# Shorter inverse-root-mean-square chain, folded softmax scaling, and split final stores

A Trainium2 kernel in Tile, reviewed for correctness before it was run.

## The reference

~~~python
import jax, jax.numpy as jnp
from jax import lax
import numpy as np
D_MODEL = 2048
BATCH = 1
SEQ = 256
DEPTH = 2
PLE_DIM = 256
POOL_EXPAND = 2
E_POOL = POOL_EXPAND * D_MODEL
POOL_WINDOWS = (2, 4, 8, 16)
N_POOL_GROUPS = len(POOL_WINDOWS)
G_POOL = E_POOL // N_POOL_GROUPS
N_HEADS = D_MODEL // 128
Q_RANK = 512
KV_RANK = 512
NOPE_DIM = 128
ROPE_DIM = 64
V_DIM = 128
QK_DIM = NOPE_DIM + ROPE_DIM
E_MLA = N_HEADS * V_DIM
ROPE_THETA = 10000.0
Q_BLOCK = 128
SM_SCALE = QK_DIM ** -0.5
NEG_INF = -1e30
EPS = 1e-6
N_POOL_LAYERS = (DEPTH + 1) // 2
N_MLA_LAYERS = DEPTH // 2
MLA_IN_DIM = Q_RANK + KV_RANK + ROPE_DIM + E_MLA
kernel_name = "hybrid_pool_mla_sandwich_ple"
def rms_norm(x, g):
    xf = x.astype(jnp.float32)
    y = xf * lax.rsqrt(jnp.mean(xf * xf, axis=-1, keepdims=True) + EPS)
    return (y * g.astype(jnp.float32)).astype(x.dtype)
def rope(x, cos, sin):
    x1, x2 = jnp.split(x.astype(jnp.float32), 2, axis=-1)
    out = jnp.concatenate([x1 * cos - x2 * sin, x2 * cos + x1 * sin], axis=-1)
    return out.astype(x.dtype)
def pool_mixer(xn, w_in, w_group, scale, w_out):
    B, S, _ = xn.shape
    z = xn @ w_in
    u, g = jnp.split(z, 2, axis=-1)
    uf = u.astype(jnp.float32)
    csum = jnp.concatenate([jnp.zeros((B, 1, E_POOL), jnp.float32), jnp.cumsum(uf, axis=1)], axis=1)
    t = jnp.arange(S)
    pooled = []
    for j, w in enumerate(POOL_WINDOWS):
        sl = slice(j * G_POOL, (j + 1) * G_POOL)
        c = csum[:, :, sl]
        lagged = jnp.concatenate([jnp.zeros((B, w - 1, G_POOL), jnp.float32), c[:, :S - w + 1]], axis=1)
        count = jnp.minimum(t + 1, w).astype(jnp.float32)[None, :, None]
        pooled.append((c[:, 1:] - lagged) / count - uf[:, :, sl])
    pooled = jnp.stack(pooled, axis=2).astype(xn.dtype)
    mixed = jnp.einsum('bsgc,gcd->bsgd', pooled, w_group).reshape(B, S, E_POOL)
    return (mixed * scale * jax.nn.silu(g)) @ w_out
def causal_block_attention(q, k, v):
    B, S, H, Dq = q.shape
    nb = S // Q_BLOCK
    qb = q.reshape(B, nb, Q_BLOCK, H, Dq).transpose(1, 0, 2, 3, 4)
    kpos = jnp.arange(S)
    def one_block(args):
        qi, blk = args
        qpos = blk * Q_BLOCK + jnp.arange(Q_BLOCK)
        s = jnp.einsum('bqhd,bkhd->bhqk', qi, k, preferred_element_type=jnp.float32) * SM_SCALE
        s = jnp.where(kpos[None, :] <= qpos[:, None], s, NEG_INF)
        pr = jax.nn.softmax(s, axis=-1).astype(v.dtype)
        return jnp.einsum('bhqk,bkhd->bqhd', pr, v)
    out = lax.map(one_block, (qb, jnp.arange(nb)))
    return out.transpose(1, 0, 2, 3, 4).reshape(B, S, H, V_DIM)
def mla_mixer(xn, cos, sin, w_in, q_norm, w_uq, kv_norm, w_ukv, w_out):
    B, S, _ = xn.shape
    z = xn @ w_in
    q_lat = z[..., :Q_RANK]
    kv_lat = z[..., Q_RANK:Q_RANK + KV_RANK]
    k_pe = z[..., Q_RANK + KV_RANK:Q_RANK + KV_RANK + ROPE_DIM]
    g = z[..., Q_RANK + KV_RANK + ROPE_DIM:]
    q = (rms_norm(q_lat, q_norm) @ w_uq).reshape(B, S, N_HEADS, QK_DIM)
    kv = (rms_norm(kv_lat, kv_norm) @ w_ukv).reshape(B, S, N_HEADS, NOPE_DIM + V_DIM)
    q_nope, q_pe = q[..., :NOPE_DIM], q[..., NOPE_DIM:]
    k_nope, v = kv[..., :NOPE_DIM], kv[..., NOPE_DIM:]
    q_pe = rope(q_pe, cos[:, :, None, :], sin[:, :, None, :])
    k_pe = rope(k_pe, cos, sin)
    q = jnp.concatenate([q_nope, q_pe], axis=-1)
    k = jnp.concatenate([k_nope, jnp.broadcast_to(k_pe[:, :, None, :], (B, S, N_HEADS, ROPE_DIM))], axis=-1)
    o = causal_block_attention(q, k, v).reshape(B, S, E_MLA)
    return (o * jax.nn.silu(g)) @ w_out
def setup_inputs(seed: int = 0) -> dict:
    key = jax.random.key(seed)
    ks = jax.random.split(key, 24)
    f32 = jnp.float32
    def nrm(k, shape, fan_in):
        return jax.random.normal(k, shape, f32) * (fan_in ** -0.5)
    def gain(k, shape):
        return 1.0 + 0.02 * jax.random.normal(k, shape, f32)
    offs = jax.random.randint(ks[2], (BATCH, 1), 0, 1024, dtype=jnp.int32)
    positions = offs + jnp.arange(SEQ, dtype=jnp.int32)[None, :]
    return {
        "x": jax.random.normal(ks[0], (BATCH, SEQ, D_MODEL), f32),
        "p": jax.random.normal(ks[1], (DEPTH, BATCH, SEQ, PLE_DIM), f32),
        "positions": positions,
        "pre_norm": gain(ks[3], (DEPTH, D_MODEL)),
        "post_norm": gain(ks[4], (DEPTH, D_MODEL)),
        "pool_w_in": nrm(ks[5], (N_POOL_LAYERS, D_MODEL, 2 * E_POOL), D_MODEL),
        "pool_w_group": nrm(ks[6], (N_POOL_LAYERS, N_POOL_GROUPS, G_POOL, G_POOL), G_POOL),
        "pool_scale": gain(ks[7], (N_POOL_LAYERS, E_POOL)),
        "pool_w_out": nrm(ks[8], (N_POOL_LAYERS, E_POOL, D_MODEL), E_POOL),
        "mla_w_in": nrm(ks[9], (N_MLA_LAYERS, D_MODEL, MLA_IN_DIM), D_MODEL),
        "mla_q_norm": gain(ks[10], (N_MLA_LAYERS, Q_RANK)),
        "mla_w_uq": nrm(ks[11], (N_MLA_LAYERS, Q_RANK, N_HEADS * QK_DIM), Q_RANK),
        "mla_kv_norm": gain(ks[12], (N_MLA_LAYERS, KV_RANK)),
        "mla_w_ukv": nrm(ks[13], (N_MLA_LAYERS, KV_RANK, N_HEADS * (NOPE_DIM + V_DIM)), KV_RANK),
        "mla_w_out": nrm(ks[14], (N_MLA_LAYERS, E_MLA, D_MODEL), E_MLA),
        "ple_norm": gain(ks[15], (DEPTH, D_MODEL)),
        "ple_w_gate": nrm(ks[16], (DEPTH, D_MODEL, D_MODEL), D_MODEL),
        "ple_w_proj": nrm(ks[17], (DEPTH, PLE_DIM, D_MODEL), PLE_DIM),
    }
def reference(x, p, positions, pre_norm, post_norm, pool_w_in, pool_w_group, pool_scale, pool_w_out,
              mla_w_in, mla_q_norm, mla_w_uq, mla_kv_norm, mla_w_ukv, mla_w_out,
              ple_norm, ple_w_gate, ple_w_proj):
    inv_freq = ROPE_THETA ** (-jnp.arange(0, ROPE_DIM, 2, dtype=jnp.float32) / ROPE_DIM)
    ang = positions.astype(jnp.float32)[..., None] * inv_freq
    cos, sin = jnp.cos(ang), jnp.sin(ang)
    h = x
    for i in range(DEPTH):
        xn = rms_norm(h, pre_norm[i])
        j = i // 2
        if i % 2 == 0:
            out = pool_mixer(xn, pool_w_in[j], pool_w_group[j], pool_scale[j], pool_w_out[j])
        else:
            out = mla_mixer(xn, cos, sin, mla_w_in[j], mla_q_norm[j], mla_w_uq[j],
                            mla_kv_norm[j], mla_w_ukv[j], mla_w_out[j])
        h = h + rms_norm(out, post_norm[i])
        gate = jax.nn.sigmoid(rms_norm(h, ple_norm[i]) @ ple_w_gate[i])
        h = h + (p[i] @ ple_w_proj[i]) * gate
    return h
_drawn_inputs = setup_inputs
def setup_inputs(seed=0):
    import zlib
    import numpy as np
    out = dict(_drawn_inputs(seed))
    spreads = {}
    factors = {'post_norm': 2.795,
     'pool_scale': 3.28,
     'mla_q_norm': 5.408,
     'mla_kv_norm': 4.137,
     'ple_norm': 22.946}
    for name, (base, spread) in spreads.items():
        noise = np.random.default_rng([zlib.crc32(name.encode()), seed]).standard_normal(out[name].shape)
        drawn = base * np.exp(spread * noise) if base else spread * noise
        out[name] = __import__('jax').numpy.asarray(drawn.astype(out[name].dtype))
    for name, factor in factors.items():
        out[name] = (out[name] * factor).astype(out[name].dtype)
    return out
~~~

## The kernel before

This version passed the check below.

~~~python
from contextlib import ExitStack
import numpy as np
import concourse.bass as bass
import concourse.tile as tile
from concourse import mybir
from concourse._compat import with_exitstack
F32 = mybir.dt.float32
F32R = mybir.dt.float32r
I32 = mybir.dt.int32
AF = mybir.ActivationFunctionType
ALU = mybir.AluOpType
AX = mybir.AxisListType
P = 128
D = 2048
T = 256
KD = D // P
E = 4096
GW = 1024
WINDOWS = (2, 4, 8, 16)
PLE = 256
H = 16
RQ = 512
RKV = 512
ROPE = 64
NOPE = 128
VD = 128
SM_SCALE = float((NOPE + ROPE) ** -0.5)
NEG = -1e30
EPS = 1e-6
THETA = 10000.0
PAD = 16
CH = 8
SLOTS = 52
N_TILES = 3248
KO_POOL = 4
RUN = 16
KO_GATE = 5
N_FREE = 2
KO_LAT = 5
KO_OUT = 5
TWO_PI = 6.283185307179586
C1 = 6.28125
C2 = 0.0019350051879882812
C3 = TWO_PI - C1 - C2
MAGIC = 12582912.0
V_PRE = (0, 80)
V_POST = (16, 96)
V_PLE = (32, 112)
V_SCALE = 48
V_Q = 128
V_KV = 132
NV = 136
K_INV = 0
K_SGN = 1
K_EDGE = (2, 3, 6, 13)
K_ZERO = 28
K_MASK = K_ZERO + P
K_ID = K_MASK + P
NK = K_ID + P
def _matrices(inp):
    mi = inp["mla_w_in"][0]
    kpe = mi[:, RQ + RKV : RQ + RKV + ROPE]
    uq = inp["mla_w_uq"][0].reshape(RQ, H, NOPE + ROPE)
    ukv = inp["mla_w_ukv"][0].reshape(RKV, H, NOPE + VD)
    w = {
        "pool_in": inp["pool_w_in"][0],
        "lat": mi[:, : RQ + RKV],
        "kpe": np.concatenate([kpe, kpe], 1),
        "mla_g": mi[:, RQ + RKV + ROPE :],
        "q_pe": uq[:, :, NOPE:].reshape(RQ, H * ROPE),
        "q_no": uq[:, :, :NOPE].reshape(RQ, H * NOPE),
        "k_no": ukv[:, :, :NOPE].reshape(RKV, H * NOPE),
        "v": ukv[:, :, NOPE:].reshape(RKV, H * VD),
        "out0": inp["pool_w_out"][0],
        "out1": inp["mla_w_out"][0],
    }
    for g in range(4):
        w[f"mix{g}"] = inp["pool_w_group"][0, g]
    for layer in range(2):
        w[f"proj{layer}"] = inp["ple_w_proj"][layer]
        w[f"gate{layer}"] = inp["ple_w_gate"][layer]
    return w
def _pack(inp, order):
    w = _matrices(inp)
    out = np.empty((N_TILES // CH, P, CH * P), np.float32)
    for i, (name, k, m) in enumerate(order):
        c, j = divmod(i, CH)
        out[c, :, j * P : (j + 1) * P] = w[name][k * P : (k + 1) * P, m * P : (m + 1) * P]
    return out
def _consts():
    c = np.zeros((P, NK), np.float32)
    inv = (THETA ** (-np.arange(0, ROPE, 2, dtype=np.float64) / ROPE)).astype(np.float32)
    c[:, K_INV] = np.tile(inv, 4)
    c[:, K_SGN] = np.tile(np.repeat(np.float32([-1.0, 1.0]), 32), 2)
    for w, at in zip(WINDOWS, K_EDGE):
        c[:, at : at + w - 1] = (w / np.arange(1, w, dtype=np.float64)).astype(np.float32)
    c[:, K_ID : K_ID + P] = np.eye(P, dtype=np.float32)
    q, k = np.arange(P)[:, None], np.arange(P)[None, :]
    c[:, K_MASK : K_MASK + P] = np.where(k <= q, 0.0, NEG).astype(np.float32)
    return c
@with_exitstack
def tile_trunk(ctx: ExitStack, tc: tile.TileContext, ws, xp, pp, pos, vec, cst, outT):
    nc = tc.nc
    n_chunks = ws.shape[0]
    one = ctx.enter_context(tc.tile_pool(name="one", bufs=1))
    wp = ctx.enter_context(tc.tile_pool(name="wp", bufs=1))
    ap = ctx.enter_context(tc.tile_pool(name="ap", bufs=1))
    psp = ctx.enter_context(tc.tile_pool(name="psp", bufs=8, space=bass.MemoryType.PSUM))
    uid = [0]
    def nm(s):
        uid[0] += 1
        return f"{s}_{uid[0]}"
    class InOrder:
        def __init__(self, engine, on):
            self.engine, self.on = engine, on
        def __getattr__(self, op):
            def emit(*a, **k):
                i = getattr(self.engine, op)(*a, **k)
                if self.on:
                    tc.keep_in_program_order(i)
            return emit
    pe, act, dve = InOrder(nc.tensor, True), InOrder(nc.scalar, False), InOrder(nc.vector, False)
    def in_order(on):
        act.on = dve.on = on
    def act_tile(dt=F32R):
        return ap.tile([P, 2 * T], dt, tag="act", name=nm("act"), bufs=SLOTS)
    halves = {}
    def f_tile(kind):
        t = halves.pop(kind, None)
        if t is not None:
            return t[:, T:]
        t = halves[kind] = act_tile(F32)
        return t[:, :T]
    def own_tile(tag, bufs):
        return ap.tile([P, T], F32, tag=tag, name=nm(tag), bufs=bufs)
    def tmp_tile():
        return own_tile("tmp", 6)
    def ps_tile():
        return psp.tile([P, 2 * T], F32, tag="ps", name=nm("ps"))
    class Weights:
        AHEAD_LOAD = 8
        AHEAD_SPLIT = 6
        def __init__(self):
            self.order = []
            self.raw, self.hl = {}, {}
            self.loaded = self.cut_to = 0
            self.rate = 2
        def load(self):
            c = self.loaded
            self.loaded += 1
            t = self.raw[c] = wp.tile([P, CH * P], F32, tag="raw", name=nm("raw"), bufs=4)
            for r in self.pieces(c):
                nc.sync.dma_start(t[:, r], ws[c][:, r])
        def cut(self):
            c = self.cut_to
            self.cut_to += 1
            hl = self.hl[c] = wp.tile([P, 2, CH * P], F32R, tag="hl", name=nm("hl"), bufs=8)
            for r in self.pieces(c):
                act.copy(hl[:, 0, r], self.raw[c][:, r])
            self.finish(c - 1)
        def finish(self, c):
            t = self.raw.pop(c, None)
            if t is not None:
                hl = self.hl[c]
                for r in self.pieces(c):
                    dve.tensor_tensor(hl[:, 1, r], t[:, r], hl[:, 0, r].bitcast(F32), ALU.subtract)
        def pieces(self, c):
            n = 2 if c < 2 else 1
            s = CH * P // n
            return [slice(i * s, (i + 1) * s) for i in range(n)]
        def run_ahead(self, n):
            c = len(self.order) // CH
            for _ in range(n):
                if self.cut_to < min(n_chunks, c + min(self.AHEAD_SPLIT, c) + 1):
                    self.cut()
        def take(self, *tiles):
            c, j = divmod(len(self.order), CH)
            n = len(tiles)
            assert j + n <= CH
            if j == 0:
                self.hl.pop(c - 1, None)
                while self.loaded < min(n_chunks, c + self.AHEAD_LOAD + 1):
                    self.load()
                while self.cut_to <= c:
                    self.cut()
                self.finish(c)
                self.run_ahead(self.rate)
            self.order += tiles
            r = slice(j * P, (j + n) * P)
            return self.hl[c][:, 0, r], self.hl[c][:, 1, r]
    W = Weights()
    vs = one.tile([P, NV], F32, name="vs")
    cs = one.tile([P, NK], F32, name="cs")
    ident = cs[:, K_ID : K_ID + P]
    ones = one.tile([P, P], F32, name="ones")
    nc.gpsimd.memset(ones, 1.0)
    mean_d = one.tile([P, 1], F32, name="mean_d")
    nc.gpsimd.memset(mean_d, 1.0 / D)
    mean_r = one.tile([P, 1], F32, name="mean_r")
    nc.gpsimd.memset(mean_r, 1.0 / RQ)
    def col(i):
        return vs[:, i : i + 1]
    def split(src, gain=None):
        t = act_tile()
        if gain is None:
            act.copy(t[:, :T], src)
            dve.tensor_tensor(t[:, T:], src, t[:, :T].bitcast(F32), ALU.subtract)
        else:
            act.activation(t[:, :T], src, AF.Copy, scale=gain)
            dve.scalar_tensor_tensor(
                t[:, T:], src, gain, t[:, :T].bitcast(F32), ALU.mult, ALU.subtract
            )
        return t
    wide = [False]
    def burst(steps, between=None):
        steps = [(ps, x, W.take(w), first, last) for ps, x, w, first, last in steps]
        wide[0] |= any(first for _, _, _, first, _ in steps)
        for i in range(2):
            for ps, x, (hi, lo), first, last in steps:
                start, stop = first and i == 0, last and i == 1
                if wide[0]:
                    pe.matmul(ps, hi, x, start=start, stop=stop)
                else:
                    pe.matmul(ps[:, :T], lo, x[:, :T], start=start, stop=stop)
            if i == 0:
                wide[0] = not wide[0]
                if between:
                    between()
    def linear(xs, name, m, between=None):
        ps = ps_tile()
        n = len(xs)
        for a in range(0, n, RUN):
            burst(
                [(ps, xs[k], (name, k, m), k == 0, k == n - 1) for k in range(a, min(n, a + RUN))],
                between if a + RUN >= n else None,
            )
        return ps
    def mm_short(ps, x, w, first, last):
        hi, lo = W.take(w)
        wide[0] = False
        pe.matmul(ps, hi, x[:, :T], start=first, stop=False)
        pe.matmul(ps, hi, x[:, T:], start=False, stop=False)
        pe.matmul(ps, lo, x[:, :T], start=False, stop=last)
    def linear_short(xs, name, m, halfway=None):
        ps = ps_tile()[:, :T]
        for k, x in enumerate(xs):
            if k == len(xs) // 2 and halfway:
                halfway()
            mm_short(ps, x, (name, k, m), k == 0, k == len(xs) - 1)
        return ps
    def outer_step(pss, x, name, k, n):
        burst([(ps, x, (name, k, m), k == 0, k == n - 1) for m, ps in enumerate(pss)])
    def whole(ps, out):
        t = tmp_tile()
        act.copy(t, ps[:, T:])
        dve.tensor_tensor(out, ps[:, :T], t, ALU.add)
        return out
    def add_square(acc, t, first):
        if first:
            act.activation(acc, t, AF.Square)
        else:
            s = tmp_tile()
            act.activation(s, t, AF.Square)
            dve.tensor_tensor(acc, acc, s, ALU.add)
    def rstd_steps(groups, mean):
        n = 2 * len(groups)
        def small(dt=F32):
            return ap.tile([P, 4], dt, tag="small", name=nm("small"), bufs=8)[:, :n]
        ps = ps_tile()
        for g, accs in enumerate(groups):
            for b in range(2):
                c = 2 * g + b
                pe.matmul(ps[:, c : c + 1], accs[0][:, b * P : (b + 1) * P], mean, start=True, stop=True)
        m = small()
        dve.tensor_scalar(m, ps[:, :n], EPS, None, ALU.add)
        y = small(I32)
        dve.tensor_scalar(y, m.bitcast(I32), -0.5, 1597463007.0, ALU.mult, ALU.add)
        y = y.bitcast(F32)
        for _ in range(3):
            t, u, z = small(), small(), small()
            dve.tensor_tensor(t, y, y, ALU.mult)
            dve.scalar_tensor_tensor(u, t, -0.5, m, ALU.mult, ALU.mult)
            dve.scalar_tensor_tensor(z, u, 1.5, y, ALU.add, ALU.mult)
            y = z
        yield None
        ps = ps_tile()
        rs = []
        for g in range(len(groups)):
            for b in range(2):
                c = 2 * g + b
                o = g * T + b * P
                pe.transpose(ps[:, o : o + P], y[:, c : c + 1].to_broadcast([P, P]), ident)
        for g in range(len(groups)):
            r = own_tile("rstd", 3)
            act.copy(r, ps[:, g * T : (g + 1) * T])
            rs.append(r)
        yield rs
    in_order(True)
    W.rate = 0
    early = one.tile([P, 1], F32, name="early")
    act.activation(early, mean_d, AF.Copy, scale=mean_r)
    x_t = []
    def load_x(queue, j):
        t = act_tile(F32)
        x_t.extend([t[:, :T], t[:, T:]])
        queue.dma_start(t, xp[:, 2 * j : 2 * j + 2, :])
    t = act_tile(F32)
    x_t += [t[:, :T], t[:, T:]]
    nc.sync.dma_start(t[:, :T], xp[:, 0, :])
    nc.sync.dma_start(vs, vec)
    W.load()
    nc.sync.dma_start(t[:, T:], xp[:, 1, :])
    for j in range(1, 4):
        load_x(nc.sync, j)
        W.load()
    u_buf = [one.tile([P, PAD + T], F32, name=f"u{i}") for i in range(2)]
    for t in u_buf:
        nc.gpsimd.memset(t[:, :PAD], 0.0)
    n_u = [0]
    def pooled(ps, rs, g):
        w = WINDOWS[g]
        u = u_buf[n_u[0] % len(u_buf)]
        n_u[0] += 1
        t = whole(ps, tmp_tile())
        dve.tensor_tensor(u[:, PAD:], t, rs, ALU.mult)
        s, n = u, PAD + T
        step = 1
        while step < w:
            z = ap.tile([P, PAD + T], F32, tag="win", name=nm("win"), bufs=2)
            lo = 2 * step - 1
            dve.tensor_tensor(z[:, lo:], s[:, lo:], s[:, lo - step : n - step], ALU.add)
            s = z
            step *= 2
        e = K_EDGE[g]
        dve.tensor_tensor(
            s[:, PAD : PAD + w - 1], s[:, PAD : PAD + w - 1], cs[:, e : e + w - 1], ALU.mult
        )
        d = tmp_tile()
        dve.scalar_tensor_tensor(d, s[:, PAD:], 1.0 / w, u[:, PAD:], ALU.mult, ALU.subtract)
        return split(d)
    def silu_gate(ps, rs):
        t = whole(ps, tmp_tile())
        dve.tensor_tensor(t, t, rs, ALU.mult)
        s = f_tile("sg")
        act.activation(s, t, AF.Silu)
        return s
    xs, pss = [], [ps_tile() for _ in range(KO_POOL)]
    for k in range(KD):
        xs.append(split(x_t[k], col(V_PRE[0] + k)))
        outer_step(pss, xs[k], "pool_in", k, KD)
        if len(x_t) < D // P:
            load_x(act, len(x_t) // 2)
        if k == KD // 2:
            nc.sync.dma_start(cs, cst)
        if k == 12:
            W.rate = 1
    acc = [own_tile("acc", 4) for _ in range(2)]
    for k in range(KD):
        add_square(acc[k % 2], x_t[k], k < 2)
        if k % 4 == 1:
            W.run_ahead(1)
    dve.tensor_tensor(acc[0], acc[0], acc[1], ALU.add)
    rs = None
    gated = []
    for g in range(4):
        pl = []
        if g == 0:
            st = rstd_steps([acc[:1]], mean_d)
            def bcast():
                nonlocal rs
                [rs] = next(st)
                W.rate = 2
            pss.append(linear(xs, "pool_in", KO_POOL))
            pss.append(linear(xs, "pool_in", KO_POOL + 1, lambda: next(st)))
            pss.append(linear(xs, "pool_in", KO_POOL + 2, bcast))
            in_order(False)
            for ps in pss:
                pl.append(pooled(ps, rs, g))
        while len(pl) < 8:
            pl.append(pooled(linear(xs, "pool_in", 8 * g + len(pl)), rs, g))
        sg = [silu_gate(linear(xs, "pool_in", 32 + 8 * g + i), rs) for i in range(8)]
        for i in range(8):
            ps = linear(pl, f"mix{g}", i)
            t = whole(ps, tmp_tile())
            dve.scalar_tensor_tensor(t, t, col(V_SCALE + 8 * g + i), sg[i], ALU.mult, ALU.mult)
            gated.append(split(t))
    def load_p(layer):
        t = act_tile(F32)
        nc.sync.dma_start(t, pp[layer])
        return [split(t[:, :T]), split(t[:, T:])]
    def load_h():
        h = []
        for j in range(KD // 2):
            t = act_tile(F32)
            nc.sync.dma_start(t, xp[:, 2 * j : 2 * j + 2, :])
            h += [t[:, :T], t[:, T:]]
        return h
    pi = ap.tile([P, T], I32, tag="tmp", name="pi", bufs=6)
    nc.gpsimd.dma_start(pi, pos.partition_broadcast(P))
    cosT = one.tile([P, T], F32, name="cosT")
    sinT = one.tile([P, T], F32, name="sinT")
    def angles():
        a, n, nh, r = (tmp_tile() for _ in range(4))
        dve.tensor_copy(a, pi)
        dve.tensor_scalar(a, a, cs[:, K_INV : K_INV + 1], None, ALU.mult)
        dve.tensor_scalar(n, a, 1.0 / TWO_PI, MAGIC, ALU.mult, ALU.add)
        dve.tensor_scalar(n, n, -MAGIC, None, ALU.add)
        dve.tensor_scalar(nh, n, MAGIC * 4096.0, None, ALU.add)
        dve.tensor_scalar(nh, nh, -MAGIC * 4096.0, None, ALU.add)
        dve.tensor_tensor(n, n, nh, ALU.subtract)
        for c in (C1, C2, C3):
            for q in (nh, n):
                dve.scalar_tensor_tensor(a, q, -c, a, ALU.mult, ALU.add)
        pi_f = float(np.nextafter(np.float32(np.pi), np.float32(0)))
        dve.tensor_scalar(a, a, pi_f, -pi_f, ALU.min, ALU.max)
        act.activation(sinT, a, AF.Sin, scale=cs[:, K_SGN : K_SGN + 1])
        dve.tensor_scalar(r, a, -1.0, None, ALU.mult)
        dve.tensor_tensor(r, r, a, ALU.max)
        dve.tensor_scalar(r, r, -1.0, TWO_PI / 4, ALU.mult, ALU.add)
        act.activation(cosT, r, AF.Sin)
    def mixer_end(layer, src, h, pss):
        name = f"out{layer}"
        o, acc, sq = [], own_tile("acc", 4), None
        for m in range(KD):
            if m == 4:
                ps_ = load_p(layer)
            if m == 6 and h is None:
                h = load_h()
            if m == 8 and layer == 0:
                angles()
            gain = col(V_POST[layer] + m)
            t = f_tile("o")
            o.append(t)
            if m == KD - 1:
                ps = linear_short(src, name, m)
                sq = tmp_tile()
                act.activation(sq, ps, AF.Square)
                act.activation(t, ps, AF.Copy, scale=gain)
                continue
            whole(pss[m] if m < len(pss) else linear(src, name, m), t)
            add_square(acc, t, m == 0)
            act.activation(t, t, AF.Copy, scale=gain)
        proj = []
        def proj_tiles(n):
            for _ in range(n):
                t = f_tile("proj")
                act.copy(t, linear_short(ps_, f"proj{layer}", len(proj)))
                proj.append(t)
        in_order(True)
        W.rate = 0
        dve.tensor_tensor(acc, acc, sq, ALU.add)
        proj_tiles(2)
        st = rstd_steps([[acc]], mean_d)
        next(st)
        proj_tiles(2)
        W.run_ahead(1)
        proj_tiles(3)
        [rs] = next(st)
        acc2 = [own_tile("acc", 4) for _ in range(2)]
        xs, pss, ts = [], [], []
        for i in range(KD + 2):
            if i < KD:
                t = tmp_tile()
                ts.append(t)
                dve.tensor_tensor(t, o[i], rs, ALU.mult)
            if 1 <= i <= KD:
                k = i - 1
                dve.tensor_tensor(h[k], h[k], ts[k], ALU.add)
                xs.append(act_tile())
                act.activation(xs[k][:, :T], h[k], AF.Copy, scale=col(V_PLE[layer] + k))
                if k < 2:
                    proj_tiles(2)
            if i >= 2:
                k = i - 2
                if k == 0:
                    pss = [ps_tile() for _ in range(KO_GATE)]
                dve.scalar_tensor_tensor(
                    xs[k][:, T:], h[k], col(V_PLE[layer] + k), xs[k][:, :T].bitcast(F32), ALU.mult, ALU.subtract
                )
                outer_step(pss, xs[k], f"gate{layer}", k, KD)
                if k == 6:
                    W.rate = 1
        for k in range(KD):
            add_square(acc2[k % 2], h[k], k < 2)
            if k in (1, 4, 7, 10):
                W.run_ahead(1)
            if k == 4:
                for m in range(N_FREE):
                    pss[m] = whole(pss[m], f_tile("z"))
            if k % 2 == 1 and k > 4 and len(proj) < KD:
                proj_tiles(1)
        dve.tensor_tensor(acc2[0], acc2[0], acc2[1], ALU.add)
        nxt = []
        st = rstd_steps([acc2[:1]], mean_d)
        rs2 = None
        def bcast():
            nonlocal rs2
            [rs2] = next(st)
            W.rate = 2
        for f in (None, lambda: next(st), bcast):
            pss.append(linear(xs, f"gate{layer}", len(pss), f))
        in_order(False)
        for m in range(KD):
            z = tmp_tile()
            if m < N_FREE:
                ps = pss[m]
            elif m < KD - 1:
                ps = whole(pss[m] if m < len(pss) else linear(xs, f"gate{layer}", m), z)
            else:
                ps = linear_short(xs, f"gate{layer}", m)
            n = P if layer == 1 and m == KD - 1 else T
            parts = [slice(i, i + n) for i in range(0, T, n)]
            for c in parts:
                dve.tensor_tensor(z[:, c], ps[:, c], rs2[:, c], ALU.mult)
                act.activation(z[:, c], z[:, c], AF.Sigmoid)
            for c in parts:
                dve.tensor_tensor(z[:, c], proj[m][:, c], z[:, c], ALU.mult)
                dve.tensor_tensor(h[m][:, c], h[m][:, c], z[:, c], ALU.add)
            if layer == 0:
                nxt.append(split(h[m], col(V_PRE[1] + m)))
            else:
                for c in parts:
                    nc.sync.dma_start(outT[m][:, c], h[m][:, c])
        return h, nxt
    h, xs = mixer_end(0, gated, None, [])
    def rope(x, out):
        sw = tmp_tile()
        for b in range(4):
            s = b ^ 1
            act.copy(sw[32 * b : 32 * b + 32, :], x[32 * s : 32 * s + 32, :])
        t = tmp_tile()
        dve.tensor_tensor(t, x, cosT, ALU.mult)
        dve.tensor_tensor(sw, sw, sinT, ALU.mult)
        dve.tensor_tensor(out, t, sw, ALU.add)
        return out
    pss = [ps_tile() for _ in range(KO_LAT)]
    for k in range(KD):
        outer_step(pss, xs[k], "lat", k, KD)
    acc = [own_tile("acc", 4) for _ in range(2)]
    for k in range(KD):
        add_square(acc[k % 2], h[k], k < 2)
    dve.tensor_tensor(acc[0], acc[0], acc[1], ALU.add)
    st = rstd_steps([acc[:1]], mean_d)
    rs = None
    def bcast():
        nonlocal rs
        [rs] = next(st)
    pss.append(linear(xs, "lat", KO_LAT))
    pss.append(linear(xs, "lat", KO_LAT + 1, lambda: next(st)))
    pss.append(linear(xs, "lat", KO_LAT + 2, bcast))
    lat, accs = [], [own_tile("acc", 4), own_tile("acc", 4)]
    def latent(m):
        ps = pss[m] if m < len(pss) else linear(xs, "lat", m)
        t = whole(ps, tmp_tile())
        z = f_tile("lat")
        dve.tensor_tensor(z, t, rs, ALU.mult)
        add_square(accs[m // 4], z, m % 4 == 0)
        lat.append(z)
    for m in range(8):
        latent(m)
    def normed(i, r, gain):
        out = []
        for m in range(4):
            z = lat[4 * i + m]
            dve.tensor_tensor(z, z, r, ALU.mult)
            out.append(split(z, col(gain + m)))
        return out
    t = whole(linear(xs, "kpe", 0), tmp_tile())
    kraw = f_tile("k")
    dve.tensor_tensor(kraw, t, rs, ALU.mult)
    kro = f_tile("k")
    rope(kraw, kro)
    def with_split(x, a, b):
        n = b - a
        t = act_tile()[:, : 2 * n] if n == T else f_tile("parts").bitcast(F32R)
        act.copy(t[:, :n], x[:, a:b])
        dve.tensor_tensor(t[:, n:], x[:, a:b], t[:, :n].bitcast(F32), ALU.subtract)
        return x, (t[:, :n], t[:, n:])
    _, kpe = with_split(kro, 0, T)
    sg = []
    def gates(n):
        for _ in range(n):
            sg.append(silu_gate(linear(xs, "mla_g", len(sg)), rs))
    gates(3)
    st = rstd_steps([[a] for a in accs], mean_r)
    next(st)
    gates(2)
    r_q, r_kv = next(st)
    ql = normed(0, r_q, V_Q)
    kvl = normed(1, r_kv, V_KV)
    qr = []
    def halves_of(r):
        u = act_tile()
        for i in range(2):
            own, other = slice(64 * i, 64 * i + 64), slice(64 - 64 * i, 128 - 64 * i)
            c = slice(T * i, T * i + T)
            act.copy(u[own, c], r[own, :])
            dve.tensor_tensor(u[other, c], r[own, :], u[own, c].bitcast(F32), ALU.subtract)
        return u
    def rope_q(n):
        for _ in range(n):
            if len(qr) < H // 2:
                t = whole(linear(ql, "q_pe", len(qr)), tmp_tile())
                qr.append(halves_of(rope(t, tmp_tile())))
    gates(1)
    while len(sg) < H:
        gates(1)
        rope_q(1)
    v = {}
    BLOCKS = ((0, P), (P, 2 * P))
    def values(g):
        pss = [ps_tile(), ps_tile()]
        wide[0] = True
        for k in range(4):
            hi, lo = W.take(*[("v", k, 4 * g + i) for i in range(4)])
            for b, ps in enumerate(pss):
                xh = kvl[k][:, b * P : (b + 1) * P]
                xl = kvl[k][:, T + b * P : T + (b + 1) * P]
                pe.matmul(ps, xh, hi, start=k == 0, stop=False)
                pe.matmul(ps, xl, hi, start=False, stop=False)
                pe.matmul(ps, xh, lo, start=False, stop=k == 3)
        hi, lo = act_tile(), act_tile()
        act.copy(hi, pss[0])
        dve.tensor_tensor(lo, pss[0], hi.bitcast(F32), ALU.subtract)
        t = act_tile(F32)
        act.copy(t, pss[1])
        v[g] = (hi, lo), t
    def product(out, a, b, first, last):
        (ah, al), (bh, bl) = a, b
        pe.matmul(out, ah, bh, start=first, stop=False)
        pe.matmul(out, ah, bl, start=False, stop=False)
        pe.matmul(out, al, bh, start=False, stop=last)
    def scores(h, qn, kn):
        ps = ps_tile()
        (qf, qs), (kf, ks) = qn, kn
        q = qr[h // 2][:, T * (h % 2) : T * (h % 2) + T]
        pe.matmul(ps[:, :P], qf[:, :P], kf[:, :P], start=True, stop=False)
        for k in kpe:
            pe.matmul(ps[:, :P], q[:, :P], k[:, :P], start=False, stop=False)
        d = ps[:, P : 3 * P]
        product(d, qs, ks, False, False)
        for i, k in enumerate(kpe):
            pe.matmul(d, q[:, P:], k, start=False, stop=i == 1)
        mx = ap.tile([P, 2], F32, tag="mx", name=nm("mx"), bufs=4)
        sm = ap.tile([P, 2], F32, tag="mx", name=nm("mx"), bufs=4)
        pr = act_tile(F32)
        for b, (o, n) in enumerate(BLOCKS):
            dve.tensor_tensor_reduce(
                pr[:, o : o + n], ps[:, o : o + n], cs[:, K_ID - n : K_ID], 1.0, -3e38,
                ALU.add, ALU.max, mx[:, b : b + 1],
            )
        dve.tensor_scalar(mx, mx, -SM_SCALE, None, ALU.mult)
        for b, (o, n) in enumerate(BLOCKS):
            act.activation(
                pr[:, o : o + n], pr[:, o : o + n], AF.Exp,
                bias=mx[:, b : b + 1], scale=SM_SCALE, accum_out=sm[:, b : b + 1],
            )
        dve.reciprocal(sm, sm)
        for b, (o, n) in enumerate(BLOCKS):
            dve.tensor_scalar(
                pr[:, o : o + n], pr[:, o : o + n], sm[:, b : b + 1], None, ALU.mult
            )
        return pr
    def flip(pr):
        ps = ps_tile()
        for b in range(3):
            pe.transpose(ps[:, b * P : (b + 1) * P], pr[:, b * P : (b + 1) * P], ident)
        t, f = act_tile(), f_tile("pt")
        act.copy(t[:, :T], ps[:, :T])
        act.copy(f[:, :P], ps[:, T : 3 * P])
        dve.tensor_tensor(t[:, T:], ps[:, :T], t[:, :T].bitcast(F32), ALU.subtract)
        return (t[:, :T], t[:, T:]), f[:, :P]
    def attend(h, pt):
        po = ps_tile()[:, :T]
        g, c = divmod(h, 4)
        vc = slice(c * VD, (c + 1) * VD)
        vs_, vf = v[g]
        product(po, [t[:, vc] for t in vs_], pt[0], True, False)
        pe.matmul(po[:, P:], vf[:, vc], pt[1], start=False, stop=True)
        z = tmp_tile()
        dve.tensor_tensor(z, po, sg[h], ALU.mult)
        return split(z)
    gated = []
    pss = None
    n_out = 0
    def out_steps(n):
        nonlocal n_out
        for _ in range(n):
            outer_step(pss, gated[n_out], "out1", n_out, H)
            n_out += 1
    qn, kn, prs, pts = {}, {}, {}, {}
    for i in range(H + 4):
        if i < H:
            if i % 4 == 0:
                values(i // 4)
            qn[i] = with_split(whole(linear(ql, "q_no", i), f_tile("qn")), P, T)
            kn[i] = with_split(whole(linear(kvl, "k_no", i), f_tile("kn")), 0, T)
        else:
            if i == H:
                pss = [ps_tile() for _ in range(KO_OUT)]
            out_steps(3)
        if 3 <= i < H + 3:
            pts[i - 3] = flip(prs.pop(i - 3))
        if i >= 4:
            gated.append(attend(i - 4, pts.pop(i - 4)))
        if 1 <= i <= H:
            prs[i - 1] = scores(i - 1, qn.pop(i - 1), kn.pop(i - 1))
    out_steps(H - n_out)
    mixer_end(1, gated, h, pss)
    assert len(W.order) == N_TILES
    return W.order
def kernel(**inputs):
    import concourse.bacc as bacc
    from concourse.bass_utils import run_bass_kernel_spmd
    a = {n: np.asarray(v) for n, v in inputs.items()}
    def vec(x):
        return x.reshape(-1, P).T
    vecs = [
        a["pre_norm"][0], a["post_norm"][0], a["ple_norm"][0], a["pool_scale"][0],
        a["pre_norm"][1], a["post_norm"][1], a["ple_norm"][1], a["mla_q_norm"][0], a["mla_kv_norm"][0],
    ]
    arrays = {
        "xp": np.ascontiguousarray(a["x"][0].T.reshape(KD, P, T).transpose(1, 0, 2)),
        "pp": np.ascontiguousarray(a["p"][:, 0].transpose(0, 2, 1).reshape(2, 2, P, T).transpose(0, 2, 1, 3)),
        "pos": np.ascontiguousarray(a["positions"].reshape(T)),
        "vec": np.ascontiguousarray(np.concatenate([vec(x) for x in vecs], 1)),
        "cst": _consts(),
    }
    nc = bacc.Bacc("TRN2", target_bir_lowering=False, num_devices=1)
    ws = nc.dram_tensor("ws", (N_TILES // CH, P, CH * P), F32, kind="ExternalInput").ap()
    aps = [
        nc.dram_tensor(n, x.shape, mybir.dt.from_np(x.dtype), kind="ExternalInput").ap()
        for n, x in arrays.items()
    ]
    out = nc.dram_tensor("outT", (KD, P, T), F32, kind="ExternalOutput").ap()
    with tile.TileContext(nc, schedule_with_timeline_sim=True) as tc:
        order = tile_trunk(tc, ws, *aps, out)
    arrays["ws"] = _pack(a, order)
    r = run_bass_kernel_spmd(nc, [arrays], core_ids=[0])
    o = r.results[0]["outT"].reshape(D, T)
    return np.ascontiguousarray(o.T).reshape(1, T, D)
~~~

## The change

The change shortens several latency-bound stretches of the kernel. The inverse RMS is computed from a seed taken straight from the PSUM sums, followed by one Newton step, in place of an integer-bit seed and three steps. The softmax scale moves into the fused add-and-reduce, so the row reduction yields the negated scaled maximum directly and one small vector instruction per head disappears. The last output tile's two halves are stored from two DMA queues.

~~~diff
--- before.py
+++ after.py
@@ -272,17 +272,14 @@
                 c = 2 * g + b
                 pe.matmul(ps[:, c : c + 1], accs[0][:, b * P : (b + 1) * P], mean, start=True, stop=True)
         m = small()
         dve.tensor_scalar(m, ps[:, :n], EPS, None, ALU.add)
-        y = small(I32)
-        dve.tensor_scalar(y, m.bitcast(I32), -0.5, 1597463007.0, ALU.mult, ALU.add)
-        y = y.bitcast(F32)
-        for _ in range(3):
-            t, u, z = small(), small(), small()
-            dve.tensor_tensor(t, y, y, ALU.mult)
-            dve.scalar_tensor_tensor(u, t, -0.5, m, ALU.mult, ALU.mult)
-            dve.scalar_tensor_tensor(z, u, 1.5, y, ALU.add, ALU.mult)
-            y = z
+        y, t, u, z = (small() for _ in range(4))
+        dve.tensor_scalar(y, ps[:, :n], EPS, -0.5, ALU.add, ALU.mult)
+        dve.tensor_tensor(t, y, y, ALU.mult)
+        dve.scalar_tensor_tensor(u, t, -0.5, m, ALU.mult, ALU.mult)
+        dve.scalar_tensor_tensor(z, u, 1.5, y, ALU.add, ALU.mult)
+        y = z
         yield None
         ps = ps_tile()
         rs = []
         for g in range(len(groups)):
@@ -518,10 +515,10 @@
                 dve.tensor_tensor(h[m][:, c], h[m][:, c], z[:, c], ALU.add)
             if layer == 0:
                 nxt.append(split(h[m], col(V_PRE[1] + m)))
             else:
-                for c in parts:
-                    nc.sync.dma_start(outT[m][:, c], h[m][:, c])
+                for c, queue in zip(parts, (nc.sync, nc.scalar)):
+                    queue.dma_start(outT[m][:, c], h[m][:, c])
         return h, nxt
     h, xs = mixer_end(0, gated, None, [])
     def rope(x, out):
         sw = tmp_tile()
@@ -645,16 +642,15 @@
         sm = ap.tile([P, 2], F32, tag="mx", name=nm("mx"), bufs=4)
         pr = act_tile(F32)
         for b, (o, n) in enumerate(BLOCKS):
             dve.tensor_tensor_reduce(
-                pr[:, o : o + n], ps[:, o : o + n], cs[:, K_ID - n : K_ID], 1.0, -3e38,
-                ALU.add, ALU.max, mx[:, b : b + 1],
+                pr[:, o : o + n], ps[:, o : o + n], cs[:, K_ID - n : K_ID], -SM_SCALE, 3e38,
+                ALU.add, ALU.min, mx[:, b : b + 1],
             )
-        dve.tensor_scalar(mx, mx, -SM_SCALE, None, ALU.mult)
         for b, (o, n) in enumerate(BLOCKS):
             act.activation(
                 pr[:, o : o + n], pr[:, o : o + n], AF.Exp,
-                bias=mx[:, b : b + 1], scale=SM_SCALE, accum_out=sm[:, b : b + 1],
+                bias=mx[:, b : b + 1], scale=-1.0, accum_out=sm[:, b : b + 1],
             )
         dve.reciprocal(sm, sm)
         for b, (o, n) in enumerate(BLOCKS):
             dve.tensor_scalar(
~~~

## The check

The check is the build for the chip, then a run in the instruction-level simulator with its race detector on. The run must end, and the outputs must be finite and agree with the reference within bounds. The ways it can end:

A. it passes
B. a data race: two accesses to the same memory (SBUF, PSUM or DRAM) that nothing orders, a PSUM bank conflict among them
C. a semaphore race: a wait that different increments can meet, or an increment or clear that is not ordered with a wait and can change what the wait sees
D. deadlock or hang: instructions wait on each other for ever, whether the build finds the cycle, the simulator stops, or the run times out
E. NaN or inf turns up in an output or on the way
F. wrong values: finite, but they differ from the reference by more than the check allows
G. a read of memory that was never written or still holds another tile's data, or an access out of bounds
H. the build refuses the kernel: no space, an operand or instruction that the hardware rules do not allow, or a check of the builder such as low-precision accumulation
I. the chip stops the program with an error

## The review, before the run

**Inverse RMS (highest risk).** The new seed is `dve.tensor_scalar(y, ps[:, :n], EPS, -0.5, ALU.add, ALU.mult)`. The removed line, `-0.5, 1597463007.0, ALU.mult, ALU.add`, fixes the operand order: first scalar with first op, then second with second. So y = -0.5·(ms + EPS), a negative linear value. It is not (ms + EPS)^-0.5.

With m = ms + EPS, the remaining lines give t = m²/4, u = -m³/8 and z = (1.5 - m³/8)·(-m/2) = -0.75m + m⁴/16. At m = 1 this is -0.6875 where 1 is needed. One Newton step cannot repair it, because the start is on the wrong side of zero. Every norm in the kernel uses this function, so a pass is excluded.

**Finite or not.** The m⁴ growth has to be followed through the layers.
- Layer 0 pre-norm: m ≈ 1, so rs ≈ -0.69 and u and g have std ≈ 0.69. With `pool_scale` ≈ 3.28 the mixer output has mean square ≈ 0.58, so its rs ≈ -0.43.
- The post-norm gain of 2.795 adds ≈ 0.81 to the mean square of h, giving ≈ 1.8. The gated projection adds ≈ 0.48, giving ≈ 2.3.
- The spread over tokens is wide. The added term goes roughly as the cube of the mixer's mean square, which itself varies by roughly 15–20%. A standard deviation near 0.4 around 2.3 is expected over 256 tokens.
- Layer 1 pre-norm: z crosses zero at m = 12^(1/3) ≈ 2.29 and then rises steeply. A token at m = 3 gets rs ≈ 2.8 and a latent mean square ≈ 24. The latent norm then returns ≈ 24⁴/16 ≈ 2·10⁴, and V reaches ≈ 4·10⁵.
- Softmax logits become huge and the rows nearly one-hot, so the mixer output for such a token is ≈ 10⁶, with mean square ≈ 10¹². Then m⁴/16 ≈ 10⁴⁷, beyond fp32, and z is inf.
- Then `t, o[i], rs` multiplies by inf, h becomes inf, and the `xs[k][:, T:]` subtraction computes inf - inf, which is NaN.
- Even a mixer output of rms ≈ 5 makes h large enough for the following PLE norm to overflow. Tokens above m ≈ 2.65 suffice, and a good share of the 256 should lie there.

If the spread were much smaller than estimated, the result would be finite and simply wrong.

**Softmax.** Assuming `tensor_tensor_reduce` applies its scale after the add, `pr` = -SM_SCALE·(s + mask). The min, started from 3e38, is -SM_SCALE·max. Exp with `scale=-1.0` and that bias gives exp(SM_SCALE·(s - max)), as before. A masked entry becomes +7.2e28 and its exp is 0. The min and the bias are the same stored number, so the largest entry gives exp(0). Dropping the in-place scale of `mx` removes one write, and each block still reads its own column. Safe.

**Slots.** Tag `small` has 8 buffers. A call now takes 5 tiles (m, y, t, u, z) where it took 11. Only z outlives the first yield, for the transpose. No slot cycle.

**PSUM.** Both `m` and `y` read the same `ps[:, :n]` on VectorE after the mean matmuls. The bank gains one tracked reader, so there is no unordered pair. One PSUM input per instruction is legal under the Trainium skill's "PSUM — Partial Sum Buffer" page.

**Stores.** `zip(parts, (nc.sync, nc.scalar))` yields one store when `parts` has one slice and two when m = 15 of layer 1. No slice is lost and the column ranges are disjoint. The ScalarE queue already issues loads through `load_x(act, ...)`. Both stores wait on the final add into h.

**Weights.** The order and count of `W.take` calls are untouched, so `N_TILES` still matches.

**Least trust:** the seed line in `rstd_steps`. The open point is whether overflow or plain disagreement is reported.

A 1%, B 1%, C 0.5%, D 1%, E 68%, F 26%, G 0.5%, H 1.5%, I 0.5%

Forecast: E

## The result

The version produced NaN or inf.

~~~text
NonfiniteError: small_2042_11273 has 248 nonfinite elements, 96.875%
~~~

## The repair

A later version passed the same check. Against the failing version:

~~~diff
--- before.py
+++ after.py
@@ -273,12 +273,15 @@
                 pe.matmul(ps[:, c : c + 1], accs[0][:, b * P : (b + 1) * P], mean, start=True, stop=True)
         m = small()
         dve.tensor_scalar(m, ps[:, :n], EPS, None, ALU.add)
-        y, t, u, z = (small() for _ in range(4))
-        dve.tensor_scalar(y, ps[:, :n], EPS, -0.5, ALU.add, ALU.mult)
-        dve.tensor_tensor(t, y, y, ALU.mult)
-        dve.scalar_tensor_tensor(u, t, -0.5, m, ALU.mult, ALU.mult)
-        dve.scalar_tensor_tensor(z, u, 1.5, y, ALU.add, ALU.mult)
-        y = z
+        y = small(I32)
+        dve.tensor_scalar(y, m.bitcast(I32), -0.5, 1597463007.0, ALU.mult, ALU.add)
+        y = y.bitcast(F32)
+        for _ in range(3):
+            t, u, z = small(), small(), small()
+            dve.tensor_tensor(t, y, y, ALU.mult)
+            dve.scalar_tensor_tensor(u, t, -0.5, m, ALU.mult, ALU.mult)
+            dve.scalar_tensor_tensor(z, u, 1.5, y, ALU.add, ALU.mult)
+            y = z
         yield None
         ps = ps_tile()
         rs = []
~~~

## Why

**Fault.** `rstd_steps` must return (ms + EPS)^-0.5. The changed seed is `dve.tensor_scalar(y, ps[:, :n], EPS, -0.5, ALU.add, ALU.mult)`, which gives y = -m/2 with m = ms + EPS. The linear formula that it replaced worked on the bit pattern (`m.bitcast(I32)`), where a multiply by -0.5 halves an exponent. On the value itself it only scales and negates.

The single step that follows gives t = m²/4, u = -m³/8 and z = -0.75m + m⁴/16. At m = 1 this is -0.6875 instead of 1. For large m it grows as m⁴/16 where the true function shrinks. Each norm thus magnifies a large input, and the next norm receives the result.

**Where the message arises.** 248 elements at 96.875% means 256 elements, which is 128 partitions by n = 2. The two-group latent norm has n = 4 and is excluded.

The number 2042 can be counted, because `nm` numbers every generated name in program order. Names other than weight chunks:
- 528 up to the end of the pool groups;
- 222 in `mixer_end(0)`, making 750;
- 196 from the `lat` projection through `rope_q`, making 946;
- 281 in attention, `KO_OUT` banks included, making 1227;
- 57 in `mixer_end(1)` up to and including the PSUM tile of its first `rstd_steps`, making 1284.

By then 2964 tiles have been taken, so c = 370 and 379 `raw` names exist. Cutting stopped at c = 369 when `W.rate = 0` was set, so there are 376 `hl` names. The sum is 2039. Then m is 2040, y is 2041, t is 2042, u is 2043 and z is 2044.

So the message names t, from `dve.tensor_tensor(t, y, y, ALU.mult)`, in the layer 1 post-norm. The tiles m and y raised nothing. The square of y leaves fp32 when |y| exceeds about 1.8e19, so m exceeded about 3.7e19 for 248 of the 256 tokens. The earlier norms had returned finite but wrong values. The layer 1 pre-norm and the latent norms in series are the path by which the mixer output can grow so far.

**Repair.** It restores the integer-bit seed, `dve.tensor_scalar(y, m.bitcast(I32), -0.5, 1597463007.0, ALU.mult, ALU.add)`, with `y.bitcast(F32)` and the loop of three steps. The seed is then positive and close to the root, the steps converge, and every norm output is bounded again. This cures the arithmetic; it does not merely quiet the check.

The folded softmax scale (`-SM_SCALE, 3e38`, `ALU.min`, `scale=-1.0`) and the two-queue store stay in the version that passed. They have nothing to do with the fault.

**Not settled.** The repair brings back the seed and the step count together. Whether the bit seed with a single step would meet the bounds was not run. The actual m values, which eight tokens stayed finite, and the meaning of the suffix 11273 are not shown.

## On a chip

Yes: the harm is plain fp32 arithmetic, not an objection of the checker, so a chip would compute the same wrong inverse RMS and be expected to carry inf and NaN towards the output. This rests on the code and on the Trainium skill's "VectorE: DVE Perf Modes" page, which gives FP32 as the engine's internal format; no chip run is shown.

## The review in hindsight

The review named the cause and the letter. The deciding step was reading the operand order from the removed line and expanding the chain to z = -0.75m + m⁴/16. Following m⁴ through layer 1 then separated overflow from plain disagreement.

One estimate was too low. The review put the mixer output of a bad token at "mean square ≈ 10¹²" and expected "m⁴/16 ≈ 10⁴⁷, beyond fp32, and z is inf". The counted tile name is t, two tiles before z in the same post-norm, so m was above about 3.7e19. The review also spoke of "a good share of the 256" tokens above its pre-norm threshold; how many lay there is not shown, but 248 overflowed in the layer 1 post-norm. Neither point changes the conclusion, but the 26% left on F was more than the growth warranted.

## What to carry to other kernels

When an iterative root or reciprocal is shortened, expand seed and steps into one closed formula and evaluate it at 1 and at a large input, checking sign and growth. A linear seed taken from a value is not the bit-pattern seed that it resembles, since it is the multiply on the bitcast integer that halves the exponent. To choose between wrong values and NaN, follow the growth exponent through every later use of the routine. Where the kernel numbers its names in program order, a numbered tile name in the tool's message can be counted back to the exact call.
